# A change to a kernel

A Trainium2 kernel in raw Bass. Each change is traced through the code before it is run; then its result is given, and at the end why.

## The inputs

From the reference program:

~~~python
D_MODEL = 1024
BATCH = 1
SEQ = 256
DEPTH = 1
GLA_HEADS = 4
GLA_DK = D_MODEL // 8
GLA_DV = D_MODEL // 4
GLA_LOWRANK = 16
GLA_GATE_NORM = 16.0
GLA_CHUNK = 64
MOBA_HEADS = 8
MOBA_HD = D_MODEL // 8
MOBA_BLOCK = 256
MOBA_TOPK = 3
MOBA_Q_CHUNK = 16
ROPE_THETA = 500000.0
ROPE_DIM = MOBA_HD // 4
PEER_HEADS = 8
PEER_NKEYS = 128
PEER_N_EXPERTS = PEER_NKEYS * PEER_NKEYS
PEER_DKEY = 256
PEER_TOPK = 16
PEER_TOKEN_CHUNK = 128
DEEPNORM_ALPHA = (2.0 * DEPTH) ** 0.25
DEEPNORM_BETA = (8.0 * DEPTH) ** -0.25
LN_EPS = 1e-5
RMS_EPS = 1e-6
NEG_INF = -1e30
GLA_QK_W = GLA_HEADS * GLA_DK
GLA_V_W = GLA_HEADS * GLA_DV
MOBA_W = MOBA_HEADS * MOBA_HD
IN_SPLITS = (GLA_QK_W, GLA_QK_W, GLA_V_W, GLA_V_W, GLA_LOWRANK, MOBA_W, MOBA_W, MOBA_W, D_MODEL, D_MODEL)
IN_IS_VALUE = (False, False, True, False, False, False, False, True, False, False)
IN_WIDTH = sum(IN_SPLITS)
IN_SPLIT_POINTS = tuple(int(v) for v in np.cumsum(IN_SPLITS)[:-1])
def setup_inputs(seed: int = 0) -> dict:
    key = jax.random.key(seed)
    ks = jax.random.split(key, 16)
    f32 = jnp.float32
    def nrm(k, shape, s):
        return jax.random.normal(k, shape, f32) * s
    col_scale = jnp.concatenate([jnp.full((w,), DEEPNORM_BETA if is_v else 1.0, f32)
                                 for w, is_v in zip(IN_SPLITS, IN_IS_VALUE)])
    return {
        "x": nrm(ks[0], (BATCH, SEQ, D_MODEL), 1.0),
        "w_in": nrm(ks[1], (DEPTH, D_MODEL, IN_WIDTH), D_MODEL ** -0.5) * col_scale,
        "gla_w_decay": nrm(ks[2], (DEPTH, GLA_LOWRANK, GLA_QK_W), GLA_LOWRANK ** -0.5),
        "gla_b_decay": nrm(ks[3], (DEPTH, GLA_QK_W), 0.1),
        "gla_norm_g": 1.0 + nrm(ks[4], (DEPTH, GLA_DV), 0.02),
        "w_out": nrm(ks[5], (DEPTH, D_MODEL, D_MODEL), D_MODEL ** -0.5 * DEEPNORM_BETA),
        "ln1_g": 1.0 + nrm(ks[6], (DEPTH, D_MODEL), 0.02),
        "ln1_b": nrm(ks[7], (DEPTH, D_MODEL), 0.02),
        "peer_w_q": nrm(ks[8], (DEPTH, D_MODEL, PEER_HEADS * PEER_DKEY), D_MODEL ** -0.5),
        "peer_sub_keys": nrm(ks[9], (DEPTH, 2, PEER_NKEYS, PEER_DKEY // 2), (PEER_DKEY // 2) ** -0.5),
        "peer_u": nrm(ks[10], (DEPTH, PEER_N_EXPERTS, D_MODEL), D_MODEL ** -0.5),
        "peer_v": nrm(ks[11], (DEPTH, PEER_N_EXPERTS, D_MODEL), DEEPNORM_BETA),
        "ln2_g": 1.0 + nrm(ks[12], (DEPTH, D_MODEL), 0.02),
        "ln2_b": nrm(ks[13], (DEPTH, D_MODEL), 0.02),
    }
def setup_inputs(seed=0):
    import zlib
    import numpy as np
    out = dict(_drawn_inputs(seed))
    spreads = {}
    factors = {'gla_norm_g': 3.701, 'ln2_g': 2.89, 'ln2_b': 2.747}
    for name, (base, spread) in spreads.items():
        noise = np.random.default_rng([zlib.crc32(name.encode()), seed]).standard_normal(out[name].shape)
        drawn = base * np.exp(spread * noise) if base else spread * noise
        out[name] = __import__('jax').numpy.asarray(drawn.astype(out[name].dtype))
    for name, factor in factors.items():
        out[name] = (out[name] * factor).astype(out[name].dtype)
    return out
~~~

## The kernel

This version passes the check below. Parts that the changes do not touch are left out, as marked.

~~~python
import numpy as np
import concourse.bass as bass
from concourse import mybir
from concourse.alu_op_type import AluOpType as ALU
F32 = mybir.dt.float32
F32R = mybir.dt.float32r
BF16 = mybir.dt.bfloat16
U32 = mybir.dt.uint32
ACT = mybir.ActivationFunctionType
AX = mybir.AxisListType
P = 128
SEQ, D = 256, 1024
NT = SEQ // P
KC = D // P
W = 1024
NS = 4
AHEAD = NS - 1
GH, GDK, GDV, GLR, GC = 4, D // 8, D // 4, 16, 64
NCH = SEQ // GC
GATE_NORM = 16.0
MH, HD = 8, D // 8
HALF = HD // 8
THETA = 500000.0
PH, NK, TOPK = 8, 128, 16
ALPHA = 2.0 ** 0.25
LN_EPS, RMS_EPS, NEG = 1e-5, 1e-6, -1e30
LOWEST = -3.0e38
CW = 512
# ... lines 29 to 33 left out
AT = {}
_o = 0
for _n, _w in ORDER:
    AT[_n] = _o
    _o += _w
PW = _o
NCHUNK = PW // CW
TILES_IN = NCHUNK * 4
TILES_OUT = D // P
TILES_Q = PH * 2
TILES_U = NK
TILES_V = NK
T_OUT = TILES_IN
T_Q = T_OUT + TILES_OUT
T_U = T_Q + TILES_Q
T_V = T_U + TILES_U
T_END = T_V + TILES_V
LOOPED = 6
HEADS = 4 * LOOPED
HEAD_STEPS = dict(transposes=0, qk_copy=1, scores=2, maxima=3, exp=4, probs=5, probs_copy=6,
                  output=7, normalize=8)
GLA_TP, GLA_QK, GLA_WITHIN, GLA_COPIES = 47, (48, 49), 51, 52
# ... lines 56 to 89 stand in the diff
        self.slot = first % NS
    def plus(self, n):
        return Tile(self.first + n, self.i, self.per)
    def number(self, add=0):
        return self.first + add if self.i is None else self.i * self.per + (self.first + add)
    def round(self, times=1, add=0):
        r = self.first // NS * times + add
        return r if self.i is None else self.i * (self.per // NS * times) + r
class Chain:
# ... lines 99 to 107 left out
    def step(self, ins):
        ins.then_inc(self.sem, 1)
        self.n += 1
    def wait(self):
        if self.i is None:
            self.eng.wait_ge(self.sem, self.n)
        else:
            hold(self.eng, self.sem, self.i * self.per + self.n, self.spare)
    def do(self, ins):
        self.step(ins)
        self.wait()
# ... lines 119 to 124 left out
def layer(nc, x, xT, w_lr, w_tiles_in, w_tiles_out, w_tiles_q, w_tiles_u, w_tiles_v, w_decay,
# ... lines 126 to 142 left out
    xt = place("xt", [P, NT, D])
# ... lines 144 to 146 left out
    stats = place("stats", [P, NT, 2, 6])
    mv = place("mv", [P, NT, 2])
    rstd = place("rstd", [P, NT])
    shift = place("shift", [P, 1])
# ... lines 151 to 153 left out
    proj = place("proj", [P, NT, PW])
# ... lines 155 to 184 left out
    rrms = place("rrms", [P, NT * GH])
# ... lines 186 to 188 left out
    H = place("H", [P, NK, SEQ])
# ... lines 190 to 215 left out
    g2b = place("g2b", [P, D], alias=act_at)
    b2b = place("b2b", [P, D], alias=act_at + D * 4)
    ps = nc.alloc_psum_tensor("ps", [P, 8, CW], F32)
    HID = (2, 3, 4, 5)
    Y_BANKS = (4, 5, 2, 3)
    DS_BANKS = ((4, 5), (6, 7), (4, 5))
    OUTB = (6, 7, 0, 1)
    names = ("raw_full0 raw_full1 raw_full2 raw_full3 raw_first zeros_ready hi_first lo_first in_xT0 in_xT1 in_xT2 in_xT3 in_lr in_x in_small "
             "in_ln1 in_ln2 hi_ready lo_ready lo_first_q tiles_used evac_act evac_dve consts "
             "act_split_hi act_split_lo lr_done lr_copied z_done z_read roped mo_tp mo_qk mo_s mo_max "
# ... lines 226 to 232 stand in the diff
    raw_full = [S[f"raw_full{n}"] for n in range(NS)]
    in_xT = [S[f"in_xT{n}"] for n in range(NS)]
# ... lines 235 to 239 left out
    def _(sp):
        def load(tile, src, wait=True):
            if wait:
                sp.wait_ge(S["tiles_used"], tile.number(1 - NS))
            sp.dma_start(raw[:, tile.slot, :], src).then_inc(raw_full[tile.slot], 16)
        sp.dma_start(raw[:, 0, 0:CW], w_tiles_in[0, :, 0:CW]).then_inc(S["raw_first"], 16)
        sp.dma_start(raw[:, 0, CW:], w_tiles_in[0, :, CW:]).then_inc(raw_full[0], 16)
        for k in range(1, NS):
            load(Tile(k), w_tiles_in[k, :, :], wait=False)
        sp.dma_start(wlr[:, :, :], w_lr).then_inc(S["in_lr"], 16)
        for dst, src in ((wdec[:, :], w_decay), (bdec[:, :], b_decay), (rope_c[:, :, :], cos),
                         (rope_s[:, :, :], sin), (keys[:, :, :], keysT),
                         (gnorm[:, :], norm_g.to_broadcast([P, GDV]))):
            sp.dma_start(dst, src).then_inc(S["in_small"], 16)
        for first, n, src, skip in ((0, TILES_IN, w_tiles_in, 1), (T_OUT, TILES_OUT, w_tiles_out, 0),
                                    (T_Q, TILES_Q, w_tiles_q, 0), (T_U, TILES_U, w_tiles_u, 0),
                                    (T_V, TILES_V, w_tiles_v, 0)):
# ... lines 257 to 267 stand in the diff
        own = Chain(pool, S["pool_own"], S["spare"])
        pool.memset(zeros[:, :].bitcast(F32), 0.0).then_inc(S["zeros_ready"], 1)
        pool.wait_ge(S["tiles_used"], 1)
        own.step(pool.memset(scan_mask[:, :], 1.0))
# ... lines 272 to 278 left out
        own.step(pool.affine_select(out=ident[:, :], in_=ident[:, :], compare_op=ALU.not_equal, fill=1.0,
                                    base=0, pattern=[[-1, P]], channel_multiplier=1))
# ... lines 281 to 284 left out
        own.do(pool.affine_select(out=chunk_mask[:, :], in_=chunk_mask[:, :], compare_op=ALU.is_ge,
                                  fill=0.0, base=0, pattern=[[1, P]], channel_multiplier=-1))
        own.do(pool.memset(chunk_mask[0:GC, GC:P], 0.0))
        pool.sem_inc(S["consts"], 1)
        pool.wait_ge(S["tiles_used"], 4)
# ... lines 290 to 292 left out
        def rope():
            pool.wait_ge(S["in_small"], 96)
            for t in range(NT):
                pool.wait_ge(S[("evac_act", "evac_dve")[t]], 4)
                heads = proj[:, t, 0:2 * D].rearrange("p (h d) -> p h d", d=HD)
# ... lines 298 to 307 left out
        def ln_bias(b, done):
            for half in range(2):
                cols = slice(half * CW, (half + 1) * CW)
                pool.tensor_tensor(xt[:, 0, cols], xt[:, 0, cols], b[:, cols], ALU.add).then_inc(S[done], 1)
        for m in range(4 * LOOPED, T_Q - AHEAD):
            for t in range(NT):
# ... lines 314 to 318 left out
                if m == TIMES_GATE_B[t]:
                    pool.wait_ge(S["gates_f"], 2)
                    pool.wait_ge(S["mo_out"], MH)
                    yb = proj[:, t, 0:D]
                    pool.tensor_tensor(yb, yb, proj[:, t, AT["gate_b"]:AT["gate_b"] + D], ALU.mult)\
                        .then_inc(S["gates_p"], 1)
        def split_lo_q(tile):
            pool.wait_ge(S["hi_ready"], tile.number(1))
            pool.tensor_tensor(wlo[:, tile.slot, :], raw[:, tile.slot, :], whi[:, tile.slot, :].bitcast(F32),
                               ALU.subtract).then_inc(S["lo_first_q"], 1)
        split_lo_q(Tile(T_Q))
        pool.wait_ge(S["in_ln1"], 32)
# ... lines 331 to 334 left out
        pool.wait_ge(S["ln_done"], 2)
        pool.tensor_copy(iota16[:, :], iota[:, 0:TOPK]).then_inc(S["iotas_ready"], 1)
        pool.tensor_copy(iota4[:, :, :], iota[:, :, None].to_broadcast([P, P, BLK])).then_inc(S["iotas_ready"], 1)
        def scale_j(c):
            pool.wait_ge(S["hot_ready"], c + 1)
            if c >= HOTS:
                pool.wait_ge(S["g_done"], c + 1 - HOTS)
            pool.tensor_tensor(hot_j[:, c % HOTS, :, :], raw_ij[:, c % HOTS, 1, :, :].rearrange("p j n -> p n j"),
                               gateT[:, c * BLK:(c + 1) * BLK, None].to_broadcast([P, BLK, P]), ALU.mult)\
# ... lines 344 to 353 stand in the diff
    @block.scalar
    def _(act):
        own = Chain(act, S["act_own"], S["spare"])
        def split_hi(tile):
            act.wait_ge(raw_full[tile.slot], tile.round(16, 16))
            act.activation(whi[:, tile.slot, :], raw[:, tile.slot, :], ACT.Copy)\
                .then_inc(S["hi_ready"], 1)
        def evac(c, bank, dst, reg):
            if reg:
                spare_hold(act, S["tiles_used"], c)
            else:
                act.wait_ge(S["tiles_used"], c)
            act.activation(dst, ps[:, bank, :], ACT.Copy).then_inc(S["evac_act"], 1)
        for k in range(NS):
            act.dma_start(xraw[:, 2 * k:2 * k + 2, :], xT[:, 2 * k:2 * k + 2, :]).then_inc(in_xT[k], 16)
        for k in range(NS):
# ... lines 370 to 372 left out
            if k == 0:
                for half, full in enumerate((S["raw_first"], raw_full[0])):
                    cols = slice(half * CW, (half + 1) * CW)
# ... lines 376 to 396 left out
        own.do(act.activation(l, l, ACT.Exp, scale=-1.0))
        act.activation(l, l, ACT.Ln, bias=1.0).then_inc(S["gl_l"], 1)
        scale = HD ** -0.5
        def gla_banks(t, h):
            return ps[:, ((6, 7), (4, 5))[t][h // 2], (h % 2) * GDV:(h % 2 + 1) * GDV]
        def y_high(b):
            act.wait_ge(S["y_tp"], b + 1)
            act.activation(ahi[:, 2 * b:2 * b + 2, :].rearrange("p k n -> p (k n)"), ps[:, Y_BANKS[b], :],
                           ACT.Copy).then_inc(S["act_split_hi"], 1)
        def gate_a_rest():
            act.wait_ge(S["tiles_used"], T_OUT)
            for t in range(NT):
                act.activation(proj[:, t, AT["gate_a"] + CW:AT["gate_a"] + D], ps[:, 2 + t, :], ACT.Sigmoid)\
                    .then_inc(S["gate_a_ready"], 1)
        for m in range(4 * LOOPED, T_OUT):
# ... lines 412 to 434 left out
            if m == GATE_B:
# ... lines 436 to 439 left out
                act.sem_inc(S["gates_f"], 1)
            for t in range(NT):
                if m == GLA_SSQ[t]:
# ... lines 443 to 446 left out
                    act.sem_inc(S["gl_ssq"], 1)
                if m == GLA_SQRT[t]:
                    act.wait_ge(S["gl_var"], t + 1)
                    act.activation(rrms[:, t * GH:(t + 1) * GH], ssq[:, t * GH:(t + 1) * GH], ACT.Sqrt)\
                        .then_inc(S["gl_sqrt"], 1)
            if m == GATE_A:
# ... lines 453 to 463 stand in the diff
                act.wait_ge(S["gl_sum"], 1)
                own.do(act.activation(gla[1][:, :, :, :], gla[0][:, :, :, :], ACT.Exp,
                                      scale=-1.0 / GATE_NORM))
                own.step(act.activation(gla[0][:, :, :, :], gla[0][:, :, :, :], ACT.Exp,
# ... lines 468 to 473 left out
        def ln_sqrt(n, t):
            act.wait_ge(S["ln_var"], NT * n + t + 1)
            act.activation(rstd[:, t:t + 1], rstd[:, t:t + 1], ACT.Sqrt).then_inc(S["ln_sqrt"], 1)
        def layer_norm(n, t):
            ln_sqrt(n, t)
# ... lines 479 to 487 stand in the diff
            if k in (TILES_OUT - AHEAD - 2, TILES_OUT - AHEAD - 1):
                n = k - (TILES_OUT - AHEAD - 2)
                act.wait_ge(S["in_ln1"], 32)
                act.wait_ge(S["act_split_lo"], NS + 4)
                for half in range(2):
                    act.activation(ps[:, LN1_BANKS[n] + half, :], (g1b, b1b)[n][:, half * CW:(half + 1) * CW], ACT.Copy)\
                        .then_inc(S["g1_ready"], 1)
# ... lines 495 to 508 left out
                act.wait_ge(S["tiles_used"], tile.number(1))
# ... lines 510 to 516 left out
        def split_h(tile):
            n = tile.number(-T_V)
            if tile.i is None:
                if tile.first - T_V >= NS:
                    act.wait_ge(S["tiles_used"], tile.number(1 - NS))
            else:
                spare_hold(act, S["tiles_used"], tile.number(1 - NS))
            src = H[:, n, :] if tile.i is None else H[:, bass.ds(n, 1), :].rearrange("p a n -> p (a n)")
            act.activation(hhi[:, tile.slot, :], src, ACT.Copy).then_inc(S["w_hi"], 1)
        for u in range(TILES_U):
# ... lines 527 to 529 left out
            act.wait_ge(S["tiles_used"], T_U + u + 1)
# ... lines 531 to 536 left out
            last.then_inc(S["hid_used"], 1)
# ... lines 538 to 541 left out
            for t in range(NT):
                if u == EXP_AT[t]:
                    act.wait_ge(S["r_neg"], t + 1)
                    act.activation(gdiff[:, 1, :], gdiff[:, 1, :], ACT.Exp).then_inc(S["r_exp"], 1)
            if u >= H_DONE:
                act.wait_ge(S["g_used"], CHUNKS)
                split_h(Tile(T_V + u - H_DONE))
        act.wait_ge(S["merged"], TILES_U - FIRST_LATE)
# ... lines 550 to 566 stand in the diff
        def split_lo(tile):
            dve.wait_ge(S["hi_ready"], tile.number(1))
            dve.tensor_tensor(wlo[:, tile.slot, :], raw[:, tile.slot, :], whi[:, tile.slot, :].bitcast(F32),
                              ALU.subtract)\
                .then_inc(S["lo_ready"], 1)
        for k in range(NS):
# ... lines 573 to 576 left out
            if k == 0:
                for half in range(2):
                    cols = slice(half * CW, (half + 1) * CW)
# ... lines 580 to 582 left out
                dve.sem_inc(S["lo_ready"], 1)
# ... lines 584 to 588 left out
                dve.wait_ge(S["tiles_used"], k + 1)
# ... lines 590 to 604 left out
                    spare_hold(dve, S["tiles_used"], tile.number(1))
                    dve.tensor_copy(proj[:, 1, bass.ds((i * 2 + k // 4) * CW, CW)],
                                    ps[:, 2 * (k // 4) + 1, :]).then_inc(S["evac_dve"], 1)
        def decay_sums():
# ... lines 609 to 630 left out
            dve.sem_inc(S["gl_sum"], 1)
        scale = HD ** -0.5
        def normalize(h):
# ... lines 634 to 636 left out
            own.wait()
# ... lines 638 to 642 left out
        def gla_banks(t, h):
            return ps[:, ((6, 7), (4, 5))[t][h // 2], (h % 2) * GDV:(h % 2 + 1) * GDV]
        def y_low(b):
            dve.wait_ge(S["act_split_hi"], NS + b + 1)
# ... lines 647 to 658 stand in the diff
            if h is not None:
                normalize(h)
# ... lines 661 to 691 left out
            if m == GLA_STATE[0]:
                dve.wait_ge(S["gl_ds"], 1)
                own.do(dve.tensor_copy(state[:, 0, :, :].rearrange("p (b h) v -> p b (h v)", b=2), ps[:, 4:6, :]))
                dve.sem_inc(S["gl_state"], 1)
            for n in range(1, NCH - 1):
                if m == GLA_STATE[n]:
# ... lines 698 to 704 left out
                    own.wait()
                    dve.sem_inc(S["gl_state"], 1)
            for t in range(NT):
                four = slice(t * GH, (t + 1) * GH)
                if m == GLA_VAR[t]:
                    dve.wait_ge(S["gl_ssq"], t + 1)
                    dve.tensor_scalar(ssq[:, four], ssq[:, four], 1.0 / GDV, RMS_EPS, ALU.mult, ALU.add)\
                        .then_inc(S["gl_var"], 1)
                if m == GLA_RMS[t]:
# ... lines 714 to 785 stand in the diff
                own.wait()
# ... lines 787 to 828 stand in the diff
            vals = sel[:, 2, 1, :].rearrange("p (h k) -> p h k", k=TOPK)
            for h in range(PH):
                ids = topi[:, h // 4, 1, h % 4 * 2 * TOPK:(h % 4 + 1) * 2 * TOPK].rearrange("p (a k) -> p a k", a=2)
                at = pos[:, 1, h * TOPK:(h + 1) * TOPK]
                dve.wait_ge(S["sc_copied"], 2 * h + 2)
# ... lines 834 to 836 left out
                own.wait()
# ... lines 838 to 840 left out
                own.wait()
                for a in range(2):
                    own.step(dve.match_replace(s[a], top[:, a, 0:8], s[a], LOWEST))
                own.wait()
# ... lines 845 to 847 left out
                own.wait()
# ... lines 849 to 867 left out
            dve.sem_inc(S["r_neg"], 1)
            yield
            dve.wait_ge(S["iotas_ready"], 2)
            for a in range(2):
                for q in range(2):
                    half = slice(q * 64, (q + 1) * 64)
                    mine = topf[:, 1, q * P:(q + 1) * P].rearrange("p (h a m) -> p h a m", h=4, a=2)[:, :, a, None, :]
                    own.do(dve.tensor_tensor(hot16[:, :, :], posf[:, 1, a * P + q * 64:a * P + (q + 1) * 64, None].to_broadcast([P, 64, TOPK]),
                                             iota16[:, None, :].to_broadcast([P, 64, TOPK]), ALU.is_equal))
# ... lines 877 to 882 stand in the diff
            dve.wait_ge(S["r_exp"], t + 1)
            e = gdiff[:, 1, :].rearrange("p (h k) -> p h k", k=TOPK)
            own.do(dve.tensor_reduce(gsum[:, :], e, AX.X, ALU.add))
            own.do(dve.reciprocal(gsum[:, :], gsum[:, :]))
            own.do(dve.tensor_tensor(sel[:, 2, 1, :].rearrange("p (h k) -> p h k", k=TOPK), e,
                                     gsum[:, :, None].to_broadcast([P, PH, TOPK]), ALU.mult))
            dve.sem_inc(S["sel_done"], 1)
        def take_sel(t):
            dve.wait_ge(S["sel_tp"], t + 1)
# ... lines 892 to 894 left out
            dve.sem_inc(S["selT_done"], 1)
        def hots(c):
# ... lines 897 to 900 left out
            dve.tensor_tensor(raw_ij[:, c % HOTS, :, :, :], iota4[:, None, :, :].to_broadcast([P, 2, P, BLK]),
                              selT[:, :, toks][:, :, None, :].to_broadcast([P, 2, P, BLK]), ALU.is_equal)\
                .then_inc(S["hot_ready"], 1)
# ... lines 904 to 927 left out
        def split_h(tile):
            n = tile.number(-T_V)
            if tile.i is None:
                dve.wait_ge(S["w_hi"], n + 1)
                src = H[:, n, :]
            else:
                dve.wait_ge(S["w_hi"], tile.number(1 - T_V))
                src = H[:, bass.ds(n, 1), :].rearrange("p a n -> p (a n)")
            dve.tensor_tensor(hlo[:, tile.slot, :], src, hhi[:, tile.slot, :].bitcast(F32), ALU.subtract)\
                .then_inc(S["w_lo"], 1)
        for u in range(TILES_U):
# ... lines 939 to 949 left out
            split_lo(Tile(T_U + u + AHEAD))
            if u in EXP_AT:
# ... lines 952 to 958 stand in the diff
                    gates(t)
            if u >= H_DONE:
                split_h(Tile(T_V + u - H_DONE))
# ... lines 962 to 964 left out
        with dve.Fori(1, TILES_V // 4 - 1) as i:
            for k in range(4):
                tile = Tile(T_V + k, i, 4).plus(AHEAD)
                split_h(tile)
                split_lo(tile)
# ... lines 970 to 977 stand in the diff
            pe.wait_ge(S["lo_ready"], tile.number(1))
        def three(out, ah, al, bh, bl, start, stop):
# ... lines 980 to 994 stand in the diff
        pe.wait_ge(S["act_split_lo"], 1)
        for kk in range(2):
            pe.wait_ge(S["lo_first"], kk + 1)
            cols = slice(kk * CW, (kk + 1) * CW)
# ... lines 999 to 1001 left out
        last.then_inc(S["tiles_used"], 1)
# ... lines 1003 to 1023 left out
        def turn(dst, src):
            return pe.transpose(dst, src, ident[:, :])
# ... lines 1026 to 1093 left out
        def gla_output(t):
            pe.wait_ge(S["gl_state"], t + 2)
            for h in range(GH):
                v = AT["v_a"] + h * GDV
                bank = ((6, 7), (4, 5))[t][h // 2]
                cols = slice((h % 2) * GDV, (h % 2 + 1) * GDV)
                last = pe.matmul(ps[:, bank, cols], attT[:, t, h, :], proj[:, t, v:v + GDV], start=True,
                                 stop=False, skip_group_check=True)
                for c in (2 * t, 2 * t + 1):
                    if c > 0:
                        rows = slice((c % 2) * GC, (c % 2 + 1) * GC)
# ... lines 1105 to 1116 stand in the diff
                if h is not None:
                    f(h)
# ... lines 1119 to 1123 left out
                if m == GLA_DS[n]:
                    gla_increment(n)
# ... lines 1126 to 1141 stand in the diff
                last = three(ps[:, OUTB[2 * t + half], :], ahi[:, k, t * P:(t + 1) * P], alo[:, k, t * P:(t + 1) * P],
# ... lines 1143 to 1150 stand in the diff
            out_half(tile, k, 0)
            out_half(tile, k, 1).then_inc(S["tiles_used"], 1)
        pe.wait_ge(S["act_split_lo"], NS + 4)
        for k in range(TILES_OUT - TAIL, TILES_OUT):
            tile = Tile(T_OUT + k)
            tile_ready(tile)
            for half in range(2):
                last = out_half(tile, k, 0, (half,))
                if k == TILES_OUT - 1:
                    last.then_inc(S[("x1_bank", "half_done")[half]], 1)
        for half in range(2):
            for k in range(TILES_OUT - TAIL, TILES_OUT):
                last = out_half(Tile(T_OUT + k), k, 1, (half,))
                if half == 1:
                    last.then_inc(S["tiles_used"], 1)
            if half == 0:
                last.then_inc(S["x1_bank"], 1)
        pe.wait_ge(S["lo_first_q"], 1)
        pe.wait_ge(S["ln_var"], 1)
# ... lines 1170 to 1177 left out
        def by_tokens(tile, bank, first=False):
            tile_ready(tile)
            for k in range(KC):
                if first and k % 4 == 0:
                    pe.wait_ge(S["act_split_lo"], NS + 6 + k // 2)
                cols = slice(k * P, (k + 1) * P)
# ... lines 1184 to 1186 left out
            last.then_inc(S["tiles_used"], 1)
# ... lines 1188 to 1213 left out
        def gate_tables(b, n, i=None):
            if i is None:
                done, used = n + 1, n + 1 - len(RING)
            else:
                done, used = i * n[0] + (n[1] + 1), i * n[0] + (n[1] + 1 - len(RING))
# ... lines 1219 to 1226 left out
        def hidden(first, end, chunks=0, base=0):
            with pe.Fori(first // 4, end // 4) as i:
                for k in range(4):
                    pe.wait_ge(S["hid_used"], i * 4 + (k - 3))
                    by_tokens(Tile(T_U + k, i, 4), HID[k])
                    if chunks == 4 or chunks == 2 and k % 2 == 1:
                        n = k if chunks == 4 else k // 2
                        gate_tables(n % 2, (chunks, base + n - first // 4 * chunks), i)
# ... lines 1235 to 1239 left out
        for k in range(4):
            m = ONE_PER_TWO + k
            pe.wait_ge(S["hid_used"], m - 3)
            by_tokens(Tile(T_U + m), HID[k])
            if k == 0:
                pe.wait_ge(S["sc_copied"], TILES_Q)
            if k % 2 == 1:
# ... lines 1247 to 1258 stand in the diff
                wh, wl = whi[:, tile.slot, cols], wlo[:, tile.slot, cols]
                pe.matmul(o, hh, wh, start=start, stop=False)
                pe.matmul(o, hh, wl, start=False, stop=False)
                last = pe.matmul(o, hl, wh, start=False, stop=stop)
            return last
        def values_ready(tile):
            pe.wait_ge(S["w_lo"], tile.number(1 - T_V))
            tile_ready(tile)
        pe.wait_ge(S["g_used"], CHUNKS)
        pe.wait_ge(S["selT_done"], NT)
        for k in range(4):
# ... lines 1270 to 1272 left out
            values(tile, 1, k == 0, False).then_inc(S["tiles_used"], 1)
        with pe.Fori(1, TILES_V // 4 - 1) as i:
            for k in range(4):
                tile = Tile(T_V + k, i, 4)
                values_ready(tile)
                values(tile, 0, False, False)
                values(tile, 1, False, False).then_inc(S["tiles_used"], 1)
        for m in range(T_END - 4, T_END - TAIL):
# ... lines 1281 to 1294 stand in the diff
    for name, width in WIDTH_IN:
        parts[name] = w_in[:, o:o + width]
# ... lines 1297 to 1336 left out
~~~

## The check

Each version is built for the chip and then run in the instruction-level simulator with its race detector on. The run must end, and the outputs must be finite and agree with the reference within bounds. A version can fail by a data race, a semaphore race, a deadlock, NaN or inf, wrong values, a read of memory that it has not written, or a refusal by the build. The simulator fills memory that was never written with NaN and refuses most reads of bytes that still belong to an earlier tile.

## Change 1, to the kernel above

~~~diff
--- before.py
+++ after.py
@@ -56,34 +56,37 @@
 SILU, TIMES_NORM = 49, (51, 52)
 GLA_DS, GLA_STATE, GLA_OUT, GLA_SSQ, GLA_VAR = (53, 54, 55), (54, 55, 56), (56, 57), (57, 58), (58, 59)
 GLA_SQRT, GLA_RMS = (59, 60), (60, 61)
-GATE_B, TIMES_GATE_B, GATE_A, Y_HALF = 56, (57, 58), 60, 61
+GATE_B, TIMES_GATE_B, GATE_A = 56, (57, 58), 60
 TAIL = 3
-Y_LATE = 2
+Y_TURN, Y_LATE = T_OUT - 1, 1
 BLK = 4
 HOTS = 2
 RING = (0, 1)
 SEL_BANKS = (6, 7)
 VB = (0, 1, 6, 7)
 LN1_BANKS = (2, 4)
+LN2_BANKS = (2, 4)
+LN2_LOADS, LN2_COPIES = 16, 14
+QW = D // 4
 NTMP = 2
 CHUNKS = SEQ // BLK
-HALF_CHUNKS = CHUNKS // NT
-ONE_PER_TWO, ONE_PER_TILE = 28, 92
-SEL_AT = (23, 83)
-EXP_AT = (20, 79)
+SLOW_CHUNKS = 28
+ONE_PER_TWO, ONE_PER_TILE = 32, 88
+SEL_AT = (27, 87)
+EXP_AT = (24, 83)
 def after(c):
-    if c < HALF_CHUNKS:
+    if c < SLOW_CHUNKS:
         return ONE_PER_TWO + 2 * c + 1
-    return ONE_PER_TILE + c - HALF_CHUNKS
+    return ONE_PER_TILE + c - SLOW_CHUNKS
 CHUNK_AFTER = {after(c): c for c in range(CHUNKS)}
 FIRST_LATE = after(0) + 1
 H_DONE = after(CHUNKS - 1) + 2
 def late_tokens(u):
     return BLK * sum(after(c) < u for c in range(CHUNKS))
-def routing_steps(t, u):
+def routing_steps(t, m):
     if t == 0:
-        return 2 - u % 2
-    return int(u % 8 != 7)
+        return 2 - m % 2
+    return int((m - TILES_Q) % 16 != 15)
 class Tile:
     def __init__(self, first, i=None, per=0):
         self.first, self.i, self.per = first, i, per
@@ -226,7 +229,7 @@
              "mo_exp mo_pt mo_ptc mo_o mo_out gl_l gl_sum gl_exp gl_tp gl_qk gl_mm gl_ks gl_att gl_ds "
              "gl_state gl_o gl_ssq gl_var gl_sqrt gates_f gates_p gate_a_ready y_ready y_tp ln_var "
              "ln_shift ln_scaled ln_sqrt ln_done x1_tp ln_done0 out_ready0 q_copied sc_done "
-             "sc_copied hid_used r_neg r_exp half_done x1_bank g1_ready sel_done sel_tp selT_done iotas_ready hot_ready "
+             "sc_copied hid_used r_neg r_exp half_done x1_bank g1_ready out_bank g2_ready sel_done sel_tp selT_done iotas_ready hot_ready "
              "hot_i_ready hot_j_ready g_done g_used merged w_hi w_lo out_ready stored dve_own "
              "pool_own act_own spare ").split()
     S = {n: nc.alloc_semaphore(n) for n in names}
@@ -257,11 +260,10 @@
             with sp.Fori(skip, n // NS) as i:
                 for k in range(NS):
                     load(Tile(first + k, i, NS), src[bass.ds(i * NS + k, 1), :, :].rearrange("a p n -> p (a n)"))
-        for t, ready in enumerate(("out_ready0", "out_ready")):
-            for half in range(2):
-                cols = slice(half * CW, (half + 1) * CW)
-                sp.wait_ge(S[ready], half + 1)
-                sp.dma_start(out[t * P:(t + 1) * P, cols], xt[:, t, cols]).then_inc(S["stored"], 16)
+        for half in range(2):
+            cols = slice(half * CW, (half + 1) * CW)
+            sp.wait_ge(S["out_ready"], half + 1)
+            sp.dma_start(out[P:2 * P, cols], xt[:, 1, cols]).then_inc(S["stored"], 16)
         sp.wait_ge(S["stored"], 32 * NT)
     @block.gpsimd
     def _(pool):
@@ -344,10 +346,12 @@
                 .then_inc(S["hot_j_ready"], 1)
         for c in range(CHUNKS):
             scale_j(c)
-        pool.wait_ge(S["tiles_used"], T_V)
-        pool.dma_start(g2b[:, :], ln2_g.to_broadcast([P, D])).then_inc(S["in_ln2"], 16)
-        pool.dma_start(b2b[:, :], ln2_b.to_broadcast([P, D])).then_inc(S["in_ln2"], 16)
-        pool.wait_ge(S["in_ln2"], 32)
+        for n, (dst, src) in enumerate(((g2b, ln2_g), (b2b, ln2_b))):
+            for quarter in range(4):
+                cols = slice(quarter * QW, (quarter + 1) * QW)
+                pool.wait_ge(S["tiles_used"], T_V + LN2_LOADS + 4 * (4 * n + quarter))
+                pool.dma_start(dst[:, cols], src[:, cols].to_broadcast([P, QW])).then_inc(S["in_ln2"], 16)
+        pool.wait_ge(S["in_ln2"], 128)
         pool.wait_ge(S["ln_scaled"], 2)
         own.do(pool.tensor_tensor(xt[:, 0, :], xt[:, 0, :], g2b[:, :], ALU.mult))
         ln_bias(b2b, "out_ready0")
@@ -453,11 +457,9 @@
                 act.wait_ge(S["tiles_used"], T_OUT - 4)
                 act.activation(proj[:, :, AT["gate_a"]:AT["gate_a"] + CW], ps[:, 0:2, :], ACT.Sigmoid)\
                     .then_inc(S["gate_a_ready"], 1)
-            if m == T_OUT - 1:
-                gate_a_rest()
+            split_hi(Tile(m + AHEAD))
+            if m == Y_TURN - 1:
                 y_high(0)
-                y_high(1)
-            split_hi(Tile(m + AHEAD))
             if q == 3 and c < NCHUNK - 2:
                 evac(m + 1, 2 * (c % 2), proj[:, 0, c * CW:(c + 1) * CW], False)
             if q == 3 and c == LOOPED + 1:
@@ -479,9 +481,11 @@
             act.wait_ge(S["ln_shift"], n + 1)
             act.activation(xt[:, t, :], xt[:, t, :], ACT.Identity, bias=shift[:, :], scale=rstd[:, t:t + 1])\
                 .then_inc(S["ln_scaled"], 1)
+        gate_a_rest()
+        y_high(1)
         for k in range(TILES_OUT - AHEAD + 1):
             split_hi(Tile(T_OUT + k + AHEAD))
-            if k == Y_LATE - 1:
+            if k == Y_LATE:
                 y_high(2)
                 y_high(3)
                 own.do(act.activation(gate_warm[:, :], ident[:, 0:1], ACT.Sqrt))
@@ -550,17 +554,30 @@
         for k in range(4):
             split_h(Tile(T_V + k + AHEAD))
             split_hi(Tile(T_V + k + AHEAD))
-        with act.Fori(1, TILES_V // 4 - 1) as i:
-            for k in range(4):
-                tile = Tile(T_V + k, i, 4).plus(AHEAD)
-                split_h(tile)
-                split_hi(tile)
+        def value_tiles(first, end):
+            with act.Fori(first, end) as i:
+                for k in range(4):
+                    tile = Tile(T_V + k, i, 4).plus(AHEAD)
+                    split_h(tile)
+                    split_hi(tile)
+        value_tiles(1, LN2_COPIES)
+        act.wait_ge(S["in_ln2"], 128)
+        for n, b in enumerate((g2b, b2b)):
+            for half in range(2):
+                act.activation(ps[:, LN2_BANKS[n] + half, :], b[:, half * CW:(half + 1) * CW], ACT.Copy)\
+                    .then_inc(S["g2_ready"], 1)
+                value_tiles(LN2_COPIES + 2 * n + half, LN2_COPIES + 2 * n + half + 1)
+        value_tiles(LN2_COPIES + 4, TILES_V // 4 - 1)
         for m in range(T_END - 4 + AHEAD, T_END):
             split_h(Tile(m))
             split_hi(Tile(m))
         own.do(act.activation(gate_warm[:, :], ident[:, 0:1], ACT.Sqrt))
         layer_norm(1, 0)
         ln_sqrt(1, 1)
+        for half in range(2):
+            cols = slice(half * CW, (half + 1) * CW)
+            act.wait_ge(S["out_ready0"], half + 1)
+            act.dma_start(out[0:P, cols], xt[:, 0, cols]).then_inc(S["stored"], 16)
     @block.vector
     def _(dve):
         own = Chain(dve, S["dve_own"], S["spare"])
@@ -647,12 +664,23 @@
             dve.tensor_tensor(alo[:, 2 * b:2 * b + 2, :].rearrange("p k n -> p (k n)"), ps[:, Y_BANKS[b], :],
                               ahi[:, 2 * b:2 * b + 2, :].rearrange("p k n -> p (k n)").bitcast(F32),
                               ALU.subtract).then_inc(S["act_split_lo"], 1)
-        def y(t, half):
-            z = proj[:, t, AT["r_a"] + half * CW:AT["r_a"] + (half + 1) * CW]
-            yb = proj[:, t, half * CW:(half + 1) * CW]
-            own.do(dve.tensor_tensor(z, z, proj[:, t, AT["gate_a"] + half * CW:AT["gate_a"] + (half + 1) * CW],
-                                     ALU.mult))
-            dve.tensor_tensor(yb, yb, z, ALU.add).then_inc(S["y_ready"], 1)
+        def y(b):
+            cols = slice(b * GDV, (b + 1) * GDV)
+            for t in range(NT):
+                z = proj[:, t, AT["r_a"]:AT["r_a"] + D][:, cols]
+                own.step(dve.tensor_tensor(z, z, proj[:, t, AT["gate_a"]:AT["gate_a"] + D][:, cols], ALU.mult))
+            own.wait()
+            for t in range(NT):
+                yb = proj[:, t, cols]
+                dve.tensor_tensor(yb, yb, proj[:, t, AT["r_a"]:AT["r_a"] + D][:, cols], ALU.add)\
+                    .then_inc(S["y_ready"], 1)
+        def times_norm(t, heads):
+            for h in heads:
+                f = proj[:, t, AT["r_a"] + h * GDV:AT["r_a"] + (h + 1) * GDV]
+                own.step(dve.scalar_tensor_tensor(out=f, in0=gla_banks(t, h),
+                                                  scalar=rrms[:, t * GH + h:t * GH + h + 1], in1=f,
+                                                  op0=ALU.mult, op1=ALU.mult))
+            own.wait()
         for m in range(4 * LOOPED, T_OUT):
             c, q = divmod(m, 4)
             h = head_at("normalize", m)
@@ -714,72 +742,37 @@
                     dve.wait_ge(S["gl_sqrt"], t + 1)
                     own.do(dve.reciprocal(rrms[:, four], rrms[:, four]))
                     dve.wait_ge(S["gates_p"], t + 1)
-                    for h in range(GH):
-                        f = proj[:, t, AT["r_a"] + h * GDV:AT["r_a"] + (h + 1) * GDV]
-                        own.step(dve.scalar_tensor_tensor(out=f, in0=gla_banks(t, h),
-                                                          scalar=rrms[:, t * GH + h:t * GH + h + 1], in1=f,
-                                                          op0=ALU.mult, op1=ALU.mult))
-                    own.wait()
-            if m == Y_HALF:
+                    times_norm(t, range(GH) if t == 0 else range(GH // 2))
+            if m == GLA_RMS[1]:
                 dve.wait_ge(S["gates_p"], 2 * NT)
                 dve.wait_ge(S["gate_a_ready"], 1)
-                for t in range(NT):
-                    y(t, 0)
-            if m == T_OUT - 1:
+                y(0)
+            if m == Y_TURN - 1:
                 y_low(0)
             split_lo(Tile(m + AHEAD))
+            if m == GLA_RMS[1]:
+                times_norm(1, range(GH // 2, GH))
+            if m == Y_TURN - 1:
+                y(1)
             if c == LOOPED + 1 or c == LOOPED and q == 3:
                 next(sums, None)
             if q == 3 and c < NCHUNK - 2:
                 dve.wait_ge(S["tiles_used"], m + 1)
                 dve.tensor_copy(proj[:, 1, c * CW:(c + 1) * CW], ps[:, 2 * (c % 2) + 1, :])\
                     .then_inc(S["evac_dve"], 1)
-        for t in range(NT):
-            dve.wait_ge(S["gate_a_ready"], t + 2)
-            y(t, 1)
         y_low(1)
+        dve.wait_ge(S["gate_a_ready"], 1 + NT)
+        y(2)
+        y(3)
         for k in range(TILES_OUT - AHEAD):
             split_lo(Tile(T_OUT + k + AHEAD))
-            if k == Y_LATE - 1:
+            if k == Y_LATE:
                 y_low(2)
                 y_low(3)
-        def layer_norm(banks, n, g, b, tiles, done):
-            def total(t):
-                for half in range(2):
-                    xs = xt[:, t, half * CW:(half + 1) * CW]
-                    own.step(dve.scalar_tensor_tensor(out=xs, in0=xs, scalar=ALPHA, in1=ps[:, banks[2 * t + half], :],
-                                                      op0=ALU.mult, op1=ALU.add))
-                own.wait()
-                for half in range(2):
-                    own.step(dve.bn_stats(stats[:, t, half, :], xt[:, t, half * CW:(half + 1) * CW]))
-                own.wait()
-                own.do(dve.bn_aggr(mv[:, t, :], stats[:, t, :, :].rearrange("p a b -> p (a b)")))
-                dve.tensor_scalar(rstd[:, t:t + 1], mv[:, t, 1:2], LN_EPS, None, ALU.add)\
-                    .then_inc(S["ln_var"], 1)
-            def apply(t):
-                dve.wait_ge(S["ln_sqrt"], NT * n + t + 1)
-                own.do(dve.reciprocal(rstd[:, t:t + 1], rstd[:, t:t + 1]))
-                halves = [slice(half * CW, (half + 1) * CW) for half in range(2)]
-                for cols in halves:
-                    own.step(dve.scalar_tensor_tensor(out=xt[:, t, cols], in0=xt[:, t, cols], scalar=mv[:, t, 0:1],
-                                                      in1=g[:, cols], op0=ALU.subtract, op1=ALU.mult))
-                own.wait()
-                for cols in halves:
-                    dve.scalar_tensor_tensor(out=xt[:, t, cols], in0=xt[:, t, cols], scalar=rstd[:, t:t + 1],
-                                             in1=b[:, cols], op0=ALU.mult, op1=ALU.add).then_inc(S[done], 1)
-            dve.wait_ge(S["half_done"], n + 1)
-            total(0)
-            dve.wait_ge(S["ln_sqrt"], NT * n + 1)
-            own.do(dve.reciprocal(rstd[:, 0:1], rstd[:, 0:1]))
-            dve.scalar_tensor_tensor(out=shift[:, :], in0=mv[:, 0, 0:1], scalar=-1.0, in1=rstd[:, 0:1],
-                                     op0=ALU.mult, op1=ALU.mult).then_inc(S["ln_shift"], 1)
-            dve.wait_ge(S["tiles_used"], tiles)
-            total(1)
-            apply(1)
-        def first_norm():
+        def norm(n, banks, gain, bank_done, gain_ready, tiles, done):
             def total(t, half):
                 xs = xt[:, t, half * CW:(half + 1) * CW]
-                own.do(dve.scalar_tensor_tensor(out=xs, in0=xs, scalar=ALPHA, in1=ps[:, OUTB[2 * t + half], :],
+                own.do(dve.scalar_tensor_tensor(out=xs, in0=xs, scalar=ALPHA, in1=ps[:, banks[2 * t + half], :],
                                                 op0=ALU.mult, op1=ALU.add))
                 own.step(dve.bn_stats(stats[:, t, half, :], xs))
             def variance(t):
@@ -787,42 +780,42 @@
                 own.do(dve.bn_aggr(mv[:, t, :], stats[:, t, :, :].rearrange("p a b -> p (a b)")))
                 dve.tensor_scalar(rstd[:, t:t + 1], mv[:, t, 1:2], LN_EPS, None, ALU.add)\
                     .then_inc(S["ln_var"], 1)
-            dve.wait_ge(S["x1_bank"], 1)
+            dve.wait_ge(S[bank_done], 1)
             total(0, 0)
-            dve.wait_ge(S["half_done"], 1)
+            dve.wait_ge(S["half_done"], n + 1)
             total(0, 1)
             variance(0)
-            dve.wait_ge(S["ln_sqrt"], 1)
+            dve.wait_ge(S["ln_sqrt"], NT * n + 1)
             own.do(dve.reciprocal(rstd[:, 0:1], rstd[:, 0:1]))
             dve.scalar_tensor_tensor(out=shift[:, :], in0=mv[:, 0, 0:1], scalar=-1.0, in1=rstd[:, 0:1],
                                      op0=ALU.mult, op1=ALU.mult).then_inc(S["ln_shift"], 1)
-            dve.wait_ge(S["x1_bank"], 2)
+            dve.wait_ge(S[bank_done], 2)
             total(1, 0)
-            dve.wait_ge(S["tiles_used"], T_Q)
+            dve.wait_ge(S["tiles_used"], tiles)
             total(1, 1)
             variance(1)
-            dve.wait_ge(S["g1_ready"], 4)
+            dve.wait_ge(S[gain_ready], 4)
             halves = [slice(half * CW, (half + 1) * CW) for half in range(2)]
             for half, cols in enumerate(halves):
                 own.step(dve.scalar_tensor_tensor(out=xt[:, 1, cols], in0=xt[:, 1, cols], scalar=mv[:, 1, 0:1],
-                                                  in1=ps[:, LN1_BANKS[0] + half, :], op0=ALU.subtract, op1=ALU.mult))
-            dve.wait_ge(S["ln_sqrt"], 2)
+                                                  in1=ps[:, gain[0] + half, :], op0=ALU.subtract, op1=ALU.mult))
+            dve.wait_ge(S["ln_sqrt"], NT * n + 2)
             own.do(dve.reciprocal(rstd[:, 1:2], rstd[:, 1:2]))
             for half, cols in enumerate(halves):
                 dve.scalar_tensor_tensor(out=xt[:, 1, cols], in0=xt[:, 1, cols], scalar=rstd[:, 1:2],
-                                         in1=ps[:, LN1_BANKS[1] + half, :], op0=ALU.mult, op1=ALU.add)\
-                    .then_inc(S["ln_done"], 1)
+                                         in1=ps[:, gain[1] + half, :], op0=ALU.mult, op1=ALU.add)\
+                    .then_inc(S[done], 1)
+        def x1_low():
             for n in range(2 * NT):
                 j, t = divmod(n, NT)
                 dve.wait_ge(S["act_split_hi"], NS + 4 + n + 1)
                 part = (slice(None), slice(4 * j, 4 * j + 4), slice(t * P, (t + 1) * P))
                 dve.tensor_tensor(alo[part], ps[:, OUTB[2 * t + j], :].rearrange("p (k n) -> p k n", n=P),
                                   ahi[part].bitcast(F32), ALU.subtract).then_inc(S["act_split_lo"], 1)
-            dve.sem_inc(S["lo_ready"], 2)
             split_lo(Tile(T_Q + 2))
         dve.wait_ge(S["in_x"], 16)
-        dve.wait_ge(S["in_ln1"], 32)
-        first_norm()
+        norm(0, OUTB, LN1_BANKS, "x1_bank", "g1_ready", T_Q, "ln_done")
+        x1_low()
         def routing(t):
             dve_max, dve_idx = dve.max, dve.max_index
             flat = cand[:, :, :].rearrange("p a b -> p (a b)")
@@ -877,6 +870,7 @@
                     yield
                     hot = hot16[:, :, :].rearrange("p (h k) m -> p h k m", h=4)
                     own.do(dve.tensor_tensor(hot, hot, mine.to_broadcast([P, 4, TOPK, TOPK]), ALU.mult))
+                    yield
                     own.do(dve.tensor_reduce(sel[:, a, 1, half], hot16[:, :, :], AX.X, ALU.add))
                     yield
         def gates(t):
@@ -952,7 +946,7 @@
                 assert next(steps, True)
             if u == EXP_AT[0] + 1:
                 steps = routing(1)
-            for _ in range(routing_steps(int(u > EXP_AT[0]), u)):
+            for _ in range(routing_steps(int(u > EXP_AT[0]), TILES_Q + u)):
                 next(steps, None)
             for t in range(NT):
                 if u == EXP_AT[t] + 1:
@@ -970,8 +964,7 @@
         for m in range(T_END - 4 + AHEAD, T_END):
             split_h(Tile(m))
             split_lo(Tile(m))
-        dve.wait_ge(S["in_ln2"], 32)
-        layer_norm(VB, 1, g2b[:, :], b2b[:, :], T_END, "out_ready")
+        norm(1, VB, LN2_BANKS, "out_bank", "g2_ready", T_END, "out_ready")
     @block.tensor
     def _(pe):
         def tile_ready(tile):
@@ -980,15 +973,16 @@
             pe.matmul(out, ah, bh, start=start, stop=False)
             pe.matmul(out, ah, bl, start=False, stop=False)
             return pe.matmul(out, al, bh, start=False, stop=stop)
-        def project(tile, c2, q):
+        def project(tile, c2, q, halves=range(NT)):
             tile_ready(tile)
-            for t in range(NT):
+            for t in halves:
                 for kk in range(2):
                     k = 2 * q + kk
                     cols = slice(kk * CW, (kk + 1) * CW)
                     last = three(ps[:, 2 * c2 + t, :], ahi[:, k, t * P:(t + 1) * P], alo[:, k, t * P:(t + 1) * P],
                                  whi[:, tile.slot, cols], wlo[:, tile.slot, cols], k == 0, k == KC - 1)
-            last.then_inc(S["tiles_used"], 1)
+            if NT - 1 in halves:
+                last.then_inc(S["tiles_used"], 1)
         pe.wait_ge(S["zeros_ready"], 1)
         for n in range(WARM):
             pe.matmul(ps[:, 7, :], zeros[:, CW:], zeros[:, 0:CW], start=True, stop=True)
@@ -1105,12 +1099,25 @@
                         last = pe.matmul(ps[rows, bank, cols], flat(3, h)[:, c * GC:(c + 1) * GC],
                                          state[:, c - 1, h, :], start=False, stop=True, skip_group_check=True)
             last.then_inc(S["gl_o"], 1)
+        def turn_y(b):
+            pe.wait_ge(S["y_ready"], NT * (b + 1))
+            for kk in range(2):
+                for t in range(NT):
+                    k = 2 * b + kk
+                    last = turn(ps[:, Y_BANKS[b], (kk * NT + t) * P:(kk * NT + t + 1) * P],
+                                proj[:, t, k * P:(k + 1) * P])
+            last.then_inc(S["y_tp"], 1)
         for m in range(4 * LOOPED, T_OUT):
             c, q = divmod(m, 4)
             if q == 0:
                 pe.wait_ge(S["evac_act"], c - 1)
                 pe.wait_ge(S["evac_dve"], c - 1)
-            project(Tile(m), c % 2, q)
+            if m == Y_TURN:
+                project(Tile(m), c % 2, q, (0,))
+                turn_y(0)
+                project(Tile(m), c % 2, q, (1,))
+            else:
+                project(Tile(m), c % 2, q)
             for step, f in (("transposes", head_transposes), ("scores", head_scores), ("probs", head_probs),
                             ("output", head_output)):
                 h = head_at(step, m)
@@ -1126,16 +1133,6 @@
             for t in range(NT):
                 if m == GLA_OUT[t]:
                     gla_output(t)
-        def turn_y(half):
-            pe.wait_ge(S["y_ready"], NT * (half + 1))
-            for b in (2 * half, 2 * half + 1):
-                for kk in range(2):
-                    for t in range(NT):
-                        k = 2 * b + kk
-                        last = turn(ps[:, Y_BANKS[b], (kk * NT + t) * P:(kk * NT + t + 1) * P],
-                                    proj[:, t, k * P:(k + 1) * P])
-                last.then_inc(S["y_tp"], 1)
-        turn_y(0)
         def out_half(tile, k, t, halves=(0, 1)):
             for half in halves:
                 cols = slice(half * CW, (half + 1) * CW)
@@ -1143,8 +1140,11 @@
                              whi[:, tile.slot, cols], wlo[:, tile.slot, cols], k == 0, k == KC - 1)
             return last
         for k in range(TILES_OUT - TAIL):
-            if k == Y_LATE:
+            if k == 1:
                 turn_y(1)
+            if k == Y_LATE + 2:
+                turn_y(2)
+                turn_y(3)
             pe.wait_ge(S["act_split_lo"], NS + k // 2 + 1)
             tile = Tile(T_OUT + k)
             tile_ready(tile)
@@ -1247,12 +1247,11 @@
                 gate_tables(k // 2, k // 2)
         hidden(ONE_PER_TWO + 4, SEL_AT[1] + 1, 2, 2)
         sel_transposes(1)
-        hidden(SEL_AT[1] + 1, ONE_PER_TILE, 2, (SEL_AT[1] + 1 - ONE_PER_TWO) // 2)
-        hidden(ONE_PER_TILE, after(CHUNKS - 1) + 1, 4, HALF_CHUNKS)
+        hidden(ONE_PER_TILE, after(CHUNKS - 1) + 1, 4, SLOW_CHUNKS)
         hidden(after(CHUNKS - 1) + 1, TILES_U)
-        def values(tile, t, start, stop):
+        def values(tile, t, start, stop, halves=(0, 1)):
             tok = slice(t * P, (t + 1) * P)
-            for half in range(2):
+            for half in halves:
                 cols = slice(half * CW, (half + 1) * CW)
                 o = ps[:, VB[2 * t + half], :]
                 hh, hl = hhi[:, tile.slot, tok], hlo[:, tile.slot, tok]
@@ -1281,14 +1280,19 @@
             values_ready(Tile(m))
             values(Tile(m), 0, False, False)
             values(Tile(m), 1, False, False).then_inc(S["tiles_used"], 1)
-        for t in range(NT):
+        for m in range(T_END - TAIL, T_END):
+            values_ready(Tile(m))
+            for half in range(2):
+                last = values(Tile(m), 0, False, m == T_END - 1, (half,))
+                if m == T_END - 1:
+                    last.then_inc(S[("out_bank", "half_done")[half]], 1)
+        for half in range(2):
             for m in range(T_END - TAIL, T_END):
-                values_ready(Tile(m))
-                last = values(Tile(m), t, False, m == T_END - 1)
-                if t == 1:
+                last = values(Tile(m), 1, False, m == T_END - 1, (half,))
+                if half == 1:
                     last.then_inc(S["tiles_used"], 1)
-            if t == 0:
-                last.then_inc(S["half_done"], 1)
+            if half == 0:
+                last.then_inc(S["out_bank"], 1)
     block.__exit__(None, None, None)
 def _columns(w_in):
     parts, o = {}, 0
~~~

### Trace

1. Hunks in order.
- Constants: `Y_HALF` goes, `Y_TURN = T_OUT - 1`, `Y_LATE` 2→1. Added are `LN2_BANKS`, `LN2_LOADS`, `LN2_COPIES` and `QW`. `SLOW_CHUNKS` is 28, `ONE_PER_TWO` 32, `ONE_PER_TILE` 88, and `SEL_AT`, `EXP_AT` and `routing_steps` are new.
- Names: `out_bank` and `g2_ready`.
- Sync: it stores only token half 1 of `out`.
- Pool: g2b/b2b are loaded in 8 quarter DMAs, `in_ln2` to 128.
- Act: `split_hi` moves ahead of `y_high(0)` at m = 62, and `gate_a_rest`/`y_high(1)` follow the loop. `y_high(2)`/`(3)` keep their place up to the index, the value loop is cut around four copies into banks 2-5, and act stores half 0.
- Vector: `y(b)` per 256 columns, `times_norm` in two parts, one `norm` for both layer norms, `x1_low` without `dve.sem_inc(S["lo_ready"], 2)`, one more `yield`, and a new argument of `routing_steps`.
- Tensor: `project` takes `halves`, `turn_y(b)` per bank, changed `hidden` ranges, and a `values` tail by bank.

2. Numbers. The widths sum to 8192, so NCHUNK = 16, T_OUT = 64, T_Q = 72, T_U = 88, T_V = 216, T_END = 344.

3. Can `turn_y(0)` at m = 63 overwrite bank 4 while it is read? `gla_banks(1, h)` puts heads 0, 1 in bank 4 and 2, 3 in bank 5. DVE at m = 60 runs `times_norm(1, range(2))`, waits, then `y(0)`, whose increments take `y_ready` to 2. PE waits `NT * (b + 1)` = 2, which closes bank 4. Bank 5 is written at k = 1 after `y_ready` 4, from `y(1)` at m = 62, later than the second `times_norm`. Banks 2, 3 at k = 3 wait for `y_ready` 8, which follows `gate_a_ready` 3, so the Sigmoid reads are over.

4. Does `y_high(0)` overwrite a projection operand? It writes `ahi[:, 0:2]` during tile 63. That tile has q = 3 and reads k = 6, 7, while k = 0, 1 were last read by tile 60, complete before `y_tp` 1. No overlap.

5. Is there a cycle around m = 62 and 63? Tile 63's hi and lo come at m = 60. PE does t = 0, waits for `y_ready` 2 (m = 60), and raises `y_tp` 1. Act has already done `split_hi` of 65, so DVE's `y_low(0)` and `split_lo` of 65 can run. PE k = 0 wants `act_split_lo` NS + 1, then tile 64, split at m = 61. k = 1 wants `y_ready` 4, and `y_high(1)` follows. k = 2 wants NS + 2, from `y_low(1)`. k = 3 turns 2 and 3, and act waits for them after `split_hi` of 68. k = 4 needs tile 68, whose low part is formed before `y_low(2)`. It runs through.

6. Are OUTB banks 6, 7, 0, 1 free at k = 0? Banks 6, 7 were read at m = 59 and banks 0, 1 before `gate_a_ready` 1; both precede `y_ready` 2. Free.

7. Chunk schedule: after(27) = 87, after(28) = 88, after(63) = 123. `hidden(36, 88, 2, 2)` covers i = 9..21: at i = 9, done = 18 + (2 + n - 18 + 1) = 3 + n, chunk 2 + n; at i = 21 the last chunk is 27. `hidden(88, 124, 4, 28)` covers i = 22..30: chunk 28 at i = 22, chunk 63 at i = 30. All bounds divide by 4.

8. Routing steps. The `assert next(steps, True)` wants the generator exhausted. The new yield adds 4. For t = 0 the calls from u = 0 to 23 number 36 against 30 before, enough. For t = 1, u = 25..82 less 31, 47, 63, 79 gives 54 against 51 before. The head part of the generator is left out, so whether 54 suffices cannot be formed. The placement of `take_sel` and `hots` is left out too.

9. LN2 loads start at tiles_used 232 and the last at 260, each on a PE tile that act reaches well before its loop index 14. Eight DMAs give 128, waited in full. The copies go to banks 2-5, whose last hidden use lies before the values, while PE writes 0, 1, 6, 7. The Fori pieces 1-14, 14-15, 15-16, 16-17, 17-18, 18-31 add up to the old 1-31. Each `scalar_tensor_tensor` in `norm` has at most one PSUM tensor input, legal for VectorE. `half_done` reaches 2, `out_bank` 2, tiles_used T_END through three increments.

10. The stores: act waits for `out_ready0` 1, 2, and sync waits `stored` for 64 in all. Four DMAs of 16 reach it.

11. The removed `dve.sem_inc(S["lo_ready"], 2)`. Who counts tiles 72 and 73 now? PE's `tile_ready` waits `pe.wait_ge(S["lo_ready"], tile.number(1))`, so tile T wants T + 1. DVE's `split_lo` adds one a tile. The m loop ends with tile 66, and the k loop, `range(TILES_OUT - AHEAD)` = 0..4, does 67..71, leaving `lo_ready` = 72. The next call is `split_lo(Tile(T_Q + 2))`, tile 74. Tiles 72 and 73 are skipped: 72's low part is made by Pool's `split_lo_q`, which increments `lo_first_q`, not `lo_ready`. The deleted line carried those two counts. Neither `norm` nor any other added line has an increment of `lo_ready`, and `x1_low` has only that of tile 74's split.

12. Is the shortage met at once? After tile 74, `lo_ready` = 73, which lets tile 72 through. From there a PE wait for tile T is met only when DVE has split T + 2. Tile T + 2 is loaded once tiles_used reaches T - 1, which holds while PE waits at T, so four slots carry the lag in principle. If a DVE wait in the left-out Q loop needs PE's current tile first, the stop comes earlier; those lines are not shown.

13. The end. DVE's last split is tile 343, `for m in range(T_END - 4 + AHEAD, T_END)`. With two counts missing `lo_ready` ends at 342. PE's tail: tile 341 wants 342, met; tile 342 wants 343, never met. `out_bank` and `half_done` stay short, DVE stands in `norm(1, ...)` at `dve.wait_ge(S[bank_done], 1)`, and act and sync wait for outputs. Could the old code have held a surplus of two? Then PE would have been released before low parts were written; the jump from 71 to 74 accounts for exactly two.

14. Weighing. The banks, operands and chunk numbers examined close. The generator count in step 8 stays open but possible only. The missing increments are certain on every schedule: the tensor engine should wait for `lo_ready` for ever, at the latest at tile T_END - 2. The forecast is a deadlock.

Verdict before the run: it deadlocks (chance of passing: 5 in 100).

### Result

The version deadlocked.

~~~text
DeadlockException: Deadlock detected!
simulate(): machine quiescent with 35 timeline(s) still parked — deadlock:
  core 0 I-2225: parked on SemWait { wait: SyncWait { sync_type: semaphore, id: 159, ant_name: Some("ln_var"), wait_mode: sem_ge_imm, wait_value: Some(3), wait_reg: None }, receive_overhead_ns: 8 }
  core 0 I-373: parked on SemWait { wait: SyncWait { sync_type: semaphore, id: 190, ant_name: Some("out_ready"), wait_mode: sem_ge_imm, wait_value: Some(1), wait_reg: None }, receive_overhead_ns: 0 }
  core 0 I-4385: parked on SemWait { wait: SyncWait { sync_type: semaphore, id: 176, ant_name: Some("out_bank"), wait_mode: sem_ge_imm, wait_value: Some(1), wait_reg: None }, receive_overhead_ns: 7 }
[cut]
~~~

## Trying a fix

Step 11 found the lost `lo_ready` increment of 2, and step 13 its end. The cut message fits: `out_bank` waits for 1 in DVE's `norm(1, ...)`, `ln_var` for 3 in act's `ln_sqrt(1, 0)`, `out_ready` for 1 in sync. The two counts must return before tile 74's split.

~~~diff
--- before.py
+++ after.py
@@ -813,4 +813,5 @@
                 dve.tensor_tensor(alo[part], ps[:, OUTB[2 * t + j], :].rearrange("p (k n) -> p k n", n=P),
                                   ahi[part].bitcast(F32), ALU.subtract).then_inc(S["act_split_lo"], 1)
+            dve.sem_inc(S["lo_ready"], 2)
             split_lo(Tile(T_Q + 2))
         dve.wait_ge(S["in_x"], 16)
~~~

`lo_ready` goes from 72 to 74 before tile 74's split makes it 75, so every later wait for T + 1 matches its tile and tile 343 gets 344. The line stands where the passing version had it. PE now runs up to two tiles closer behind the splits, and the new `values` tail, the second norm and the stores run to the end for the first time. Their counts close on paper, so a hidden second fault is the smaller risk. Chance of passing: 88 in 100.

The patched version passed the check.

The run confirms that the two counts were the only fault the check meets; the patched version was not run on a chip. One line cures it and gives up nothing of the change; no hunk was tested alone. As far as the count goes, "Must return before tile 74's split" is too strong: even without the counts PE passes tile 341.

## Why change 1 failed

The rule comes from the code: `tile_ready` makes PE wait for T + 1 on a semaphore to which DVE's `split_lo` adds one per tile, so each tile that DVE skips needs its count from elsewhere. Who splits tile 73 is left out. The removed `sem_inc` protected the passing kernel.

On a chip the same wait could not be met; the Trainium skill's page "Debugging Trainium Hangs" names unsatisfiable semaphore waits as a cause of hangs (not run).

The trace in hindsight. The forecast of a deadlock was right, by the real cause: step 11 found the missing counts and step 13 the place. Step 13 is false in "act and sync wait for outputs": only sync does, while act stands earlier, in `ln_sqrt(1, 0)`. Steps 3, 5 and 6 misplace the norm steps by one: `GLA_RMS` is (60, 61), so DVE runs `times_norm(1, range(2))` and `y(0)` at m = 61, not 60, and reads banks 6, 7 at m = 60, not 59. The order on DVE, and so their conclusions, stay the same. Step 3 is also false in that bank 2 waits for `y_ready` 8: `turn_y(2)` writes it after `y_ready` 6, and only `turn_y(3)`, which writes bank 3, waits for 8. Count 6 too is reached only after DVE's wait for `gate_a_ready` 3, so the conclusion holds. Step 12's doubt of an earlier stop is settled: the run reached the second norm. The assert doubt of step 8, resting on left-out generator lines, is settled too: the program was built, and the patched version with the same 54 calls passes.

To carry over. When code that increments a semaphore is rewritten, list every removed increment and recount that semaphore to its last wait. Work done by another engine under another semaphore may have been counted only by that line, and producers running ahead can hide the shortage until the final tiles.
